# A change to a kernel

A Trainium2 kernel in raw Bass. Each change is traced through the code before it is run; then its result is given, and at the end why.

## The inputs

From the reference program:

~~~python
D_MODEL = 1024
BATCH = 1
SEQ = 256
DEPTH = 2
DEC_BATCH = 8
DEC_SEQ = 1
PAST_LEN = 2048
PAGE_SIZE = 128
N_RET_LAYERS = (DEPTH + 1) // 2
N_HG_LAYERS = DEPTH // 2
RET_HEADS = 4
RET_DK = D_MODEL // RET_HEADS
RET_DV = 2 * D_MODEL // RET_HEADS
RET_QK = RET_HEADS * RET_DK
RET_V = RET_HEADS * RET_DV
HG_EXPAND = 128
HG_HEADS = D_MODEL // HG_EXPAND
HG_DK = HG_EXPAND
HG_DV = D_MODEL // HG_HEADS
HG_W = HG_HEADS * HG_DK
D_FF = 2816
N_EXPERTS = 8
TOP_K = 2
D_FF_EXPERT = 3584
CHUNK = 64
ROPE_THETA = 10000.0
NORM_EPS = 1e-6
GN_EPS = 1e-5
kernel_name = "retnet_hgrn2_hybrid_moe_step"
F32 = jnp.float32
_drawn_inputs = setup_inputs
def setup_inputs(seed: int = 0) -> dict:
    key = jax.random.key(seed)
    ks = jax.random.split(key, 24)
    nrm = lambda k, shape, s: jax.random.normal(k, shape, F32) * s
    d = D_MODEL
    return {
        "x_prompt": nrm(ks[0], (BATCH, SEQ, d), 1.0),
        "x_sample": nrm(ks[1], (DEC_BATCH, DEC_SEQ, d), 1.0),
        "state_retention": nrm(ks[2], (N_RET_LAYERS, DEC_BATCH, RET_HEADS, RET_DK, RET_DV), 0.1),
        "state_hgrn": nrm(ks[3], (N_HG_LAYERS, DEC_BATCH, HG_HEADS, HG_DK, HG_DV), 0.5),
        "norm_mix_g": 1.0 + nrm(ks[4], (DEPTH, d), 0.02),
        "norm_ffn_g": 1.0 + nrm(ks[5], (DEPTH, d), 0.02),
        "final_norm_g": 1.0 + nrm(ks[6], (d,), 0.02),
        "ret_w_in": nrm(ks[7], (N_RET_LAYERS, d, 2 * RET_QK + 2 * RET_V), d ** -0.5),
        "ret_gn_g": 1.0 + nrm(ks[8], (N_RET_LAYERS, RET_V), 0.02),
        "ret_w_out": nrm(ks[9], (N_RET_LAYERS, RET_V, d), RET_V ** -0.5),
        "hg_w_in": nrm(ks[10], (N_HG_LAYERS, d, 4 * HG_W), d ** -0.5),
        "hg_lb_param": 1.0 + nrm(ks[11], (DEPTH, HG_W), 0.1),
        "hg_norm_g": 1.0 + nrm(ks[12], (N_HG_LAYERS, HG_HEADS * HG_DV), 0.02),
        "hg_w_out": nrm(ks[13], (N_HG_LAYERS, HG_HEADS * HG_DV, d), (HG_HEADS * HG_DV) ** -0.5),
        "ffn_w_gate": nrm(ks[14], (N_RET_LAYERS, d, D_FF), d ** -0.5),
        "ffn_w_up": nrm(ks[15], (N_RET_LAYERS, d, D_FF), d ** -0.5),
        "ffn_w_down": nrm(ks[16], (N_RET_LAYERS, D_FF, d), D_FF ** -0.5),
        "moe_router": nrm(ks[17], (N_HG_LAYERS, d, N_EXPERTS), d ** -0.5),
        "moe_w_gate": nrm(ks[18], (N_HG_LAYERS, N_EXPERTS, d, D_FF_EXPERT), d ** -0.5),
        "moe_w_up": nrm(ks[19], (N_HG_LAYERS, N_EXPERTS, d, D_FF_EXPERT), d ** -0.5),
        "moe_w_down": nrm(ks[20], (N_HG_LAYERS, N_EXPERTS, D_FF_EXPERT, d), D_FF_EXPERT ** -0.5),
    }
def setup_inputs(seed=0):
    import zlib
    import numpy as np
    out = dict(_drawn_inputs(seed))
    spreads = {}
    factors = {}
    for name, (base, spread) in spreads.items():
        noise = np.random.default_rng([zlib.crc32(name.encode()), seed]).standard_normal(out[name].shape)
        drawn = base * np.exp(spread * noise) if base else spread * noise
        out[name] = __import__('jax').numpy.asarray(drawn.astype(out[name].dtype))
    for name, factor in factors.items():
        out[name] = (out[name] * factor).astype(out[name].dtype)
    return out
~~~

## The kernel

This version passes the check below. Parts that the changes do not touch are left out, as marked.

~~~python
from contextlib import ExitStack
import numpy as np
import concourse.bass as bass
from concourse import mybir
ALU = mybir.AluOpType
ACT = mybir.ActivationFunctionType
F32 = mybir.dt.float32
F32R = mybir.dt.float32r
I32 = mybir.dt.int32
U32 = mybir.dt.uint32
AX = mybir.AxisListType
P = 128
D = 1024
KD = D // P
NP_ = 256
NS = 8
NT = NP_ + NS
PAST = 2048
RH, RDK, RDV = 4, 256, 512
# ... lines 20 to 47 left out
for _n, _w in (("ident", P), ("mean_d", P), ("eps", 2),
               ("cos", NT), ("sin", NT), ("dmask", RH * 256), ("dout", 2 * RH), ("osel", NS), ("room", 96), ("ones", P), ("col_gn", 64), ("col_hg", 64), ("hsel", NS), ("work", 4 * NT),
# ... lines 50 to 54 left out
def constants():
# ... lines 56 to 68 left out
    scale = RDK ** -0.5
    dm = np.zeros((P, RH, 2, P))
    for h in range(RH):
        dm[:, h, 0] = np.where(t >= s, np.exp(np.maximum(t - s, 0) * lg[h]), 0.0) * scale
        dm[:, h, 1] = np.exp((t + P - s) * lg[h]) * scale
    put("dmask", dm.astype(f))
    do = np.zeros((P, 2, RH))
    for st in range(2):
        for h in range(RH):
            do[:, st, h] = np.exp((NP_ - 1 - st * P - np.arange(P)) * lg[h]) * scale
# ... lines 79 to 85 left out
    put("mean_d", np.full((P, P), 1.0 / D, f))
    put("ones", np.ones((P, P), f))
    put("col_gn", np.broadcast_to(np.eye(2, 32) / RDV, (P, 2, 32)).astype(f))
# ... lines 89 to 96 left out
    va = np.ones((P, 3), f)
# ... lines 98 to 135 left out
def fills():
    order = []
    add = order.append
    for j in range(4):
        add((("xt", j), 4 + j))
    add((("xt", 4), 0))
    add((("xt", 5), 1))
    add((("xt", 6), 3))
    add((("ms", 0), 7))
    n = 0
    def tile(kind, i):
        nonlocal n
        add(((kind, i), n % 4))
        n += 1
    m = 0
    def ret_tile(kind, i):
        nonlocal m
        add(((kind, i), m % 3))
        m += 1
    def retention_fills(t):
        h, j = min(t // 8, RH), t % 8 if t < 8 * RH else t - 8 * RH
        ret_tile(*(("qk", QK_TILES[h][j]) if h < RH and j < 4 else ("v", 4 * h + j - 4) if h < RH else ("g", j)))
        if h and j == 0:
            add((("vtr", 4 * h - 1), 4))
            add((("sc", h - 1), 5))
        if h and j == 1:
            add((("kdt", h - 1), 4))
        if h and j in (2, 3):
            add((("o", h - 1, j - 2), 7 - j))
        if h and j == 4:
            add((("st", h - 1, 0), 5))
            add((("st", h - 1, 1), 4))
        if h < RH and j > 4:
            add((("vtr", 4 * h + j - 5), 4))
        if h < RH and j == 7:
            add((("kq", h), 5))
        for p in pairs_after(t):
            if p % 4 == 0:
                add((("orow", p // 4), 3))
            for u in (2 * p, 2 * p + 1):
                add((("vb", u), 6 + u % 2))
        for g in turns_after(t):
            add((("sot", g), 5))
        for name in norms_after(t, "mup", "mu", "vap", "var"):
            add((name, NORM_BANK.get(name, 5)))
    for t in range(8 * RH + 16):
        retention_fills(t)
    for kind in ("mup", "mu", "vap", "var"):
# ... lines 184 to 195 stand in the diff
    for i in range(8):
        tile("hq", i)
    for t in range(16):
        add((HG_TILE[t], t % 2))
        if 1 <= t <= 9:
            add((("itr", t - 1), (t - 1) % 2))
        if t == 10:
            for j in range(2):
                add((("srow", j), 3 - j))
        if 1 <= t <= 8:
            add((("ib", 0, t - 1), 3))
            add((("ib", 1, t - 1), 2))
        for p in products_after(t):
            for j in range(2 if p == HG_CROSS else 4):
                add(((("kt", j) if p == HG_STATE else ("cr", j) if p == HG_CROSS else ("lv", p, j)), 4 + j))
        if t == 12:
            for j in range(4):
                add((("ho", j), 4 + j))
        if t == 13:
            for j in range(2):
                add((("hs", j), 2 + j))
            add((("hvar", 0), 4))
    for h in range(HH):
        add((("hrs", h), (5, 6, 7, 4, 2, 3)[h % 6]))
    assert n % 4 == 0
    for i in range(8):
        add((("hw", i), i % 3))
        if i == 0:
            add((("lg", 0), 7))
        if i in (0, 4):
            for t in range(3):
                add((("tok", t, i // 4), 4 + t))
    add((("rk", 0), 1))
    add((("first", 0), 0))
    add((("first", 1), 7))
    count = [0] * 8
    out = {}
    for name, b in order:
        assert name not in out
        out[name] = (b, count[b])
        count[b] += 1
    return out, count
def hybrid_step(nc, ins, outs):
    FILL, BANKS = fills()
    with ExitStack() as ctx:
        def sb(name, shape, dt=F32, scope=ctx):
            return scope.enter_context(nc.sbuf_tensor(name, shape, dt))
        def sem(name):
            return ctx.enter_context(nc.semaphore(name))
# ... lines 245 to 248 left out
        with ExitStack() as mixers:
            ring = sb("ring", [P, RING * PIECE], scope=mixers)
            x_mem = sb("xT", [P, KD * NT], scope=mixers)
            arena = sb("arena", [P, 14256], scope=mixers)
            h_mem = sb("hT", [P, KD * NT], scope=mixers)
            std = sb("std", [P, NT], scope=mixers)
            rstd = sb("rstd", [P, NT], scope=mixers)
        with ExitStack() as swiglu:
# ... lines 257 to 259 left out
            sb("xT_in_swiglu", [P, KD * NT], scope=swiglu)
            hid_lo_mem = sb("hidden_low", [P, 16 * NT], F32R, scope=swiglu)
            h_parts = sb("h_parts", [P, 2 * KD * NT], F32R, scope=swiglu)
            hid_hi_mem = sb("hidden_high", [P, FT * NT], F32R, scope=swiglu)
        with ExitStack() as projections:
            sb("ring_in_projections", [P, N_SLOT * PIECE], scope=projections)
            n_lo_mem = sb("normed_low", [P, KD * NT], F32R, scope=projections)
            sb("ring_rest_in_projections", [P, (RING - N_SLOT) * PIECE - KD * NT], scope=projections)
            sb("xT_in_projections", [P, KD * NT], scope=projections)
# ... lines 269 to 272 left out
            n_hi_mem = sb("normed_high", [P, KD * NT], F32R, scope=projections)
# ... lines 274 to 279 left out
        ps = ctx.enter_context(nc.psum_tensor("ps", [P, 8, 512], F32))
# ... lines 281 to 285 left out
        ident, ones = cc("ident"), cc("ones")
# ... lines 287 to 289 left out
        col_gn = cc("col_gn").rearrange("p (h m) -> p h m", h=2)
# ... lines 291 to 293 left out
        eps_n, eps_g = cc("eps")[:, 0:1], cc("eps")[:, 1:2]
# ... lines 295 to 302 left out
        xT = part(x_mem, 0, KD, NT)
        hT = part(h_mem, 0, KD, NT)
        scratch = (HI_SLOT + 1) * PIECE
        n_hi = part(n_hi_mem, 0, KD, NT)
        n_lo = part(n_lo_mem, 0, KD, NT)
        o_hi = part(o_hi_mem, 0, 16, NT)
        o_lo = part(o_lo_mem, 0, 16, NT)
        oH_hi = part(o_hi_mem, 0, KD, NT)
        oH_lo = n_hi
        x_in = part(arena, 0, 3, D)
        vrow_mix = part(arena, 3 * D, P)[0:16]
        vrow = part(arena, 3 * D + P, P)
# ... lines 315 to 325 left out
        o_rows = part(ring, scratch + UNITS * 1024 + 1024, RDV)
        spare = N_SLOT * PIECE + KD * NT
# ... lines 328 to 333 left out
        h_hi = part(h_parts, 0, KD, NT)
        h_lo = part(h_parts, KD * NT, KD, NT)
# ... lines 336 to 340 left out
        sq_at = [part(arena, 4224, KD, NT), hT, part(arena, 4224, KD, NT)]
        fw_hi = part(ring_lo[HI_SLOT], 0, FPL, D)
# ... lines 343 to 347 left out
        i_tok = part(arena, 10496, 2, D)
# ... lines 349 to 357 left out
        zeros = part(ring, scratch + 7168, 1, D)
# ... lines 359 to 368 left out
        x_tok = part(earena, 0, 3, D)
        h_tok = part(earena, 3072, 3, D)
# ... lines 371 to 373 left out
        y_out = part(cst, CONST["ones"][0], TG, 512)
# ... lines 375 to 378 left out
        xe = part(xe_mem, 0, KD, C)
        g_group = part(hide_mem, 384, 1, 256)
        hide = [part(hide_mem, h * HB * C, HB, C) for h in range(2)]
        squares_at = [h_tok[:, 0, :], xe_mem[:, 0:D], hide_mem[:, 0:D]]
# ... lines 383 to 420 left out
        ya = part(ring, MOE_SLOT[0] * PIECE, 3, D)
        yb = part(ring, MOE_SLOT[1] * PIECE, 3, D)
        yf = x_tok
        y_scr = nc.dram_tensor("y_scr", (YROWS, D), F32)
# ... lines 425 to 439 left out
        squares = sem("squares")
# ... lines 441 to 457 left out
        fw_hi_ok = sem("dense_weights_high")
# ... lines 459 to 518 left out
        def bank(name, parts=P):
            return ps[0:parts, FILL[name][0], :]
        def filled(eng, name):
            b, k = FILL[name]
            eng.wait_ge(bank_full[b], k + 1)
        def frees(ins, name):
            ins.then_inc(bank_free[FILL[name][0]], 1)
        def freed(eng, name):
            b, k = FILL[name]
            eng.wait_ge(bank_free[b], k + 1)
# ... lines 529 to 536 left out
        for h in range(RH):
            a, b, c = 256 * h, RH * RDK + 256 * h, 2 * RH * RDK + RDV * h
            dense.append((("rwq", h), [(rwi[:, :, a:a + 256], 8, 256), (rwi[:, :, b:b + 256], 8, 256)]))
            dense.append((("rwv", h), [(rwi[:, :, c:c + RDV], 8, 512)]))
        for j in range(4):
            o = 2 * RH * RDK + RH * RDV + 512 * j
# ... lines 543 to 578 left out
        F0 = len(blocks)
# ... lines 580 to 587 left out
        F1 = len(blocks)
# ... lines 589 to 616 left out
        def block_closes(n):
            return blocks[n][7] + blocks[n][8] == DEPTH.get(blocks[n][0][0], KD)
# ... lines 619 to 625 left out
        def moe_source(e, kind, h, z):
            if kind == "d":
                rows = ins["moe_w_down"][0][bass.ds(e, 1), HALF * h:HALF * h + HALF, :]
                return rows.rearrange("e (p j) n -> p e (j n)", p=P)[:, :, PIECE * z:PIECE * z + D * moe_blocks(kind, z)]
            w = moe_g if kind == "g" else moe_u
            return w[:, bass.ds(e, 1), 2 * z:2 * z + 2, HALF * h:HALF * h + HALF]
        def moe_dest(kind, t, z):
            if kind == "d":
                return moe_piece(t)[:, 0:D * moe_blocks(kind, z)].rearrange("p (e n) -> p e n", e=1)
# ... lines 635 to 650 left out
        def _(sp):
# ... lines 652 to 678 left out
            for t in range(EP):
# ... lines 680 to 685 left out
                elif t < MRING and MOE_SLOT[t] == HI_SLOT + 2:
# ... lines 687 to 689 left out
                elif t < MRING and MOE_SLOT[t] < RING:
# ... lines 691 to 693 left out
                elif t < MRING:
# ... lines 695 to 726 left out
        def _(pool):
# ... lines 728 to 764 left out
            for c in range(ZERO_PARTS):
                consumed(pool, LAST_BLOCK[("fgu", c)])
                w = YROWS // P // ZERO_PARTS
                pool.dma_start(by_tile[:, w * c:w * c + w, :], zeros.to_broadcast([P, w, D])).then_inc(zero_stored, 16)
# ... lines 769 to 774 left out
            pool.dma_start(gfin, ins["final_norm_g"].partition_broadcast(P)).then_inc(rows_in, 16)
            freed(pool, ("lv", 4, 3))
            pool.dma_start(g_row, ins["norm_ffn_g"][1].partition_broadcast(P)).then_inc(rows_in, 16)
            filled(pool, ("hvar", 0))
            for c in range(4):
                pool.dma_start(g_group[32 * c:32 * c + 32, 0, :],
                               ins["norm_ffn_g"][1][256 * c:256 * c + 256].partition_broadcast(32)).then_inc(rows_in, 16)
            filled(pool, ("ho", 3))
            nc.gpsimd.memset(x_tok[:, 2, :], 0.0).then_inc(x_pad_ok, 1)
            pool.wait_ge(h_tok_ok, 3)
            pool.wait_ge(rows_ok, 1)
            pool.wait_ge(xe_ok, 1)
            for t in range(3):
                m = P if t < 2 else NS
                for w in range(2):
                    pool.indirect_dma_start(y_scr[:, :], bass.IndirectOffsetOnAxis(ap=rowi[0:m, w, t:t + 1], axis=0),
                                            h_tok[0:m, t, :], None).then_inc(x_scattered, 16)
            pool.wait_ge(w_seen, 32)
            for t in (2, 0, 1):
                m = P if t < 2 else NS
                for w, dst in enumerate((ya, yb)):
                    pool.indirect_dma_start(dst[0:m, t, :], None, y_scr[:, :],
                                            bass.IndirectOffsetOnAxis(ap=rowi[0:m, w, t:t + 1], axis=0))\
                        .then_inc(ya_in[t], 16)
        @block.scalar
        def _(act):
            A = nc.scalar
            steps = [0]
            def link(i):
                steps[0] += 1
                i.then_inc(act_step, 1)
                act.wait_ge(act_step, steps[0])
            act.dma_start(cst[:, 0:FIRST], ins["consts"][:, 0:FIRST]).then_inc(s_c, 16)
            act.dma_start(vrow_mix, ins["norm_mix_g"].rearrange("l (k p) -> (l k) p", p=P)).then_inc(s_mix, 16)
            act.dma_start(x_in[0:NS, 2, :], ins["x_sample"].rearrange("b s d -> (b s) d")).then_inc(x_arrived[2], 16)
            for src, r, n in ((ins["norm_ffn_g"].rearrange("l (k p) -> (l k) p", p=P), VEC["ffn"], 16),
                              (ins["ret_gn_g"].rearrange("l (k p) -> (l k) p", p=P), VEC["gn"], 16),
                              (ins["hg_norm_g"].rearrange("l (k p) -> (l k) p", p=P), VEC["hgn"], 8),
                              (ins["hg_lb_param"].rearrange("l (k p) -> (l k) p", p=P), VEC["lb"], 16)):
                act.dma_start(vrow[r - 16:r + n - 16, :], src).then_inc(s_v, 16)
            def gain_high(n, hi, k):
                A.activation(hi[:, k, :], xT[:, k, :], ACT.Copy, scale=vec[:, GAIN[n] + k:GAIN[n] + k + 1])\
                    .then_inc(h_hi_ok, 1)
# ... lines 818 to 825 stand in the diff
                else:
                    act.wait_ge(arrived[where[blocks[n][1]]], need[blocks[n][1]])
                if n >= FPL:
                    consumed(act, n - FPL)
                A.copy(block_hi(n), block_raw(n)).then_inc(fw_hi_ok, 1)
            def ahead(name):
                for n in blocks_of(name):
                    if n + FPL < NB:
                        high_part(n + FPL)
            def norm_part(kind, h):
                filled(act, (kind, h))
                frees(A.copy(std[:, :], bank((kind, h))[:, 0:NT]), (kind, h))
            def norm_square(h):
                freed(act, ("mu", h))
                A.activation(o_sq, oT[:, 4 * h:4 * h + 4, :], ACT.Square).then_inc(sq_ok, 1)
            def norm_root(h):
                filled(act, ("var", h))
                if h:
                    act.wait_ge(scaled_ok, h)
                frees(A.activation(group_std, bank(("var", h))[:, 0:NT], ACT.Sqrt, bias=eps_g), ("var", h))
            def head_high(h):
                A.copy(o_hi[:, 4 * h:4 * h + 4, :], oT[:, 4 * h:4 * h + 4, :]).then_inc(o_hi_ok, 1)
            act.wait_ge(pad_zero, 1)
            A.activation(table_mark[:, 0:1], ring[:, spare:spare + 1], ACT.Sqrt)
            act.wait_ge(s_c, 16)
            for j in (2, 3):
                filled(act, ("xt", j))
                frees(A.copy(xT[:, 4 * (j % 2):4 * (j % 2) + 4, P:2 * P],
                             bank(("xt", j)).rearrange("p (a t) -> p a t", a=4)), ("xt", j))
                if j == 3:
                    high_part(0)
            for i in (0, 2, 4, 1, 3):
                freed(act, ("xt", i))
            for c in range(4):
                square(0, c)
            freed(act, ("xt", 5))
            act.wait_ge(h_hi_ok, 4)
            for k in range(4, KD):
                gain_high(0, n_hi, k)
            for n in range(1, 3):
                high_part(n)
            root(0)
            high_part(3)
            for t in range(8 * RH + 16):
# ... lines 870 to 874 left out
                elif h < RH:
# ... lines 876 to 882 left out
                if h and j == 1:
# ... lines 884 to 887 left out
                    for st in range(2):
                        i = A.activation(kdec[:, st, :], bank(("kdt", g))[:, 256 * st:256 * st + 256], ACT.Copy,
                                         scale=dout[:, st, g:g + 1])
# ... lines 891 to 903 left out
                for p_ in pairs_after(t):
# ... lines 905 to 912 left out
                    for u in (2 * p_, 2 * p_ + 1):
                        S = unit[:, u % UNITS, :]
                        A.activation(S, S, ACT.Copy, scale=GAMMA[hd]).then_inc(unit_decayed, 1)
                for kind, hd in norms_after(t, "mup", "vap", "var"):
                    if kind == "var":
                        norm_root(hd)
                    else:
                        norm_part(kind, hd)
# ... lines 921 to 924 left out
            norm_part("mup", last)
            for n in range(W0, F0):
                if n == W0:
                    norm_square(last)
                    A.activation(table_mark[:, 0:1], eps_n, ACT.Sqrt)
                    norm_part("vap", last)
# ... lines 931 to 933 left out
                if n == F0 - 1:
                    freed(act, ("wo", 7))
                    gain_high(1, h_hi, 7)
# ... lines 937 to 939 left out
                if block_closes(n):
                    i = blocks[n][0][1]
                    if n < F0 - 1:
                        freed(act, ("wo", i))
                        gain_high(1, h_hi, i)
                    if i % 2:
                        square(1, i // 2)
            for n in range(F0, F1):
                kind, i = blocks[n][0]
                if n == F1 - 1:
                    freed(act, ("fd", i))
                    gain_high(2, n_hi, i)
                high_part(n + FPL)
                if n == F0:
# ... lines 954 to 963 left out
                if kind == "fd" and block_closes(n):
                    if n < F1 - 1:
                        freed(act, ("fd", i))
                        gain_high(2, n_hi, i)
# ... lines 968 to 1001 left out
            for t in range(16):
# ... lines 1003 to 1022 left out
                if t < HH:
                    act.wait_ge(hu_in[t % HUNITS], 16 * (t // HUNITS + 1))
                    for b in range(NS):
                        S = hunit[t % HUNITS][:, b, :]
                        d = A.activation(S, S, ACT.Copy, scale=fsmp[:, t, b:b + 1])
# ... lines 1028 to 1039 left out
                if t == 13:
# ... lines 1041 to 1048 left out
                    frees(A.activation(std8, bank(("hvar", 0))[:, 0:NT], ACT.Sqrt, bias=eps_n), ("hvar", 0))
                    A.activation(table_mark[:, 0:1], eps_n, ACT.Silu)
# ... lines 1051 to 1053 left out
            A.activation(table_mark[:, 1:2], eps_n, ACT.Sqrt)
# ... lines 1055 to 1073 left out
            for t in range(3):
                m = P if t < 2 else NS
                A.activation(std_tok[0:m, t:t + 1], sq_tok[0:m, 1, t:t + 1], ACT.Sqrt, bias=sq_bias[0:m, t:t + 1],
                             scale=1.0 / D).then_inc(std_tok_ok, 1)
            x_rows(1)
            act.wait_ge(e_in, 1)
            for t in range(3):
                i = A.activation(top2[:, t, :], top2[:, t, :], ACT.Exp, scale=rstd_tok[:, t:t + 1])
# ... lines 1082 to 1085 left out
            with act.Fori(0, rounds) as r:
                for e in range(NE):
# ... lines 1088 to 1091 left out
                    for q in range(2):
                        A.copy(y_out[64 * q:64 * q + 32], ps[64 * q + 32:64 * q + 64, b:b + TG, :]).then_inc(y_half_ok, 1)
# ... lines 1094 to 1097 left out
                    for h in range(2):
# ... lines 1099 to 1101 left out
                        A.activation(act_g, ps[:, b:b + TG, 0:GW], ACT.Silu).then_inc(gate_ok, 1)
            A.activation(red3[:, 0:1], eps_n, ACT.Sqrt)
            for t in range(TG):
# ... lines 1105 to 1108 left out
                A.copy(y_hi[:, t, :], ps[:, moe_bank(NE - 1, 4) + t, :]).then_inc(last_hi_ok, 1)
            for t in range(3):
# ... lines 1111 to 1114 left out
                A.activation(fsum[0:m, t:t + 1], fsum[0:m, t:t + 1], ACT.Sqrt, bias=eps_n[0:m], scale=1.0 / D)\
# ... lines 1116 to 1124 left out
        def _(dve):
# ... lines 1126 to 1162 left out
            def row_scale(n):
                freed(dve, ("ms", n))
                link(V.reciprocal(rstd[:, :], std[:, :]))
# ... lines 1166 to 1177 left out
            for k in range(KD):
                if k < 4:
                    V.tensor_scalar(n_hi[:, k, :], xT[:, k, :], vec[:, GAIN[0] + k:GAIN[0] + k + 1], None, ALU.mult)\
                        .then_inc(h_hi_ok, 1)
                gain_low(0, n_hi, n_lo, k)
# ... lines 1183 to 1342 left out
            for n in range(W0, F0):
# ... lines 1344 to 1355 left out
                if n == F0 - 1:
                    freed(dve, ("wo", 7))
                    for m in (6, 7):
                        gain_low(1, h_hi, h_lo, m)
                    pending = []
                low_part(n + FPL)
                if block_closes(n) and n < F0 - 1:
                    for m in pending:
                        freed(dve, ("wo", m))
                        gain_low(1, h_hi, h_lo, m)
# ... lines 1366 to 1369 left out
            for n in range(F0, F1):
                kind, i = blocks[n][0]
                if n == F0:
# ... lines 1373 to 1384 left out
                if n == F1 - 1:
                    freed(dve, ("fd", i))
                    gain_low(2, n_hi, n_lo, i)
                if n != F0:
# ... lines 1389 to 1393 left out
                if kind == "fd" and block_closes(n) and n < F1 - 1:
                    freed(dve, ("fd", i))
                    gain_low(2, n_hi, n_lo, i)
# ... lines 1397 to 1425 left out
            def operands(p):
# ... lines 1427 to 1434 left out
                elif p == HG_CROSS:
# ... lines 1436 to 1523 left out
            for i in range(8):
# ... lines 1525 to 1527 left out
                if i == 6:
                    dve.wait_ge(sq_tok_ok, 3)
                    V.tensor_scalar(sq_bias[:, 0:2], sq_tok[:, 0, 0:2], 1.0 / D, NEPS, ALU.mult, ALU.add)
                    V.tensor_scalar(sq_bias[0:NS, 2:3], sq_tok[0:NS, 0, 2:3], 1.0 / D, NEPS, ALU.mult, ALU.add)\
# ... lines 1532 to 1585 left out
            def turn_rows(rows, t0=0, t1=TG):
                return V.transpose(xe.rearrange("p k (t s) -> p t k s", t=TG)[:, t0:t1],
                                   rows[:, t0:t1].rearrange("p t (f b) -> p t b f", b=KD))
# ... lines 1589 to 1615 left out
            with dve.Fori(0, rounds) as r:
                for e in range(NE):
                    i = r * NE + e
                    b = moe_bank(e - 1, 4)
                    for q in range(2):
                        z = slice(64 * q, 64 * q + 32)
                        dve.wait_ge(y_half_ok, i * 2 + (q + 1))
                        V.tensor_tensor(y_out[z], ps[z, b:b + TG, :], y_out[z], ALU.add).then_inc(y_ok, 1)
                    for h in range(2):
# ... lines 1625 to 1627 left out
                        V.tensor_tensor(act_g, act_g, ps[:, b:b + TG, 0:GW], ALU.mult).then_inc(mult_ok, 1)
# ... lines 1629 to 1632 left out
                    for t in range(TG):
                        for c in range(4):
                            j = V.transpose(xe[32 * c:32 * c + 32, :, 32 * t:32 * t + 32],
                                            x_row[32 * t:32 * t + 32, 256 * c:256 * c + 256].rearrange("p (f b) -> p b f", b=KD))
                    j.then_inc(xe_ok, 1)
                    if e == 0:
                        dve.wait_ge(last_pos_full, r + 1)
                        for t in range(TG):
                            V.tensor_scalar(last_sel[:, t, :], ps[:, POS_BANK, 0:NT], 32.0 * t, cc("place"),
# ... lines 1642 to 1648 left out
            def late(t):
                m = P if t < 2 else NS
                dve.wait_ge(last_full, t + 1)
                V.scalar_tensor_tensor(out=yf[0:m, t, :].rearrange("p (a n) -> p a n", a=2),
                                       in0=ps[0:m, last_bank[t]:last_bank[t] + 2, :], scalar=w_slot[0:m, t:t + 1],
# ... lines 1654 to 1663 left out
            for t in range(TG):
                dve.wait_ge(last_hi_ok, t + 1)
                V.tensor_tensor(y_lo[:, t, :], ps[:, moe_bank(NE - 1, 4) + t, :], y_hi[:, t, :].bitcast(F32), ALU.subtract)\
# ... lines 1667 to 1672 left out
        def _(pe):
            def claim(name):
                b, k = FILL[name]
                if k:
                    pe.wait_ge(bank_free[b], k)
            def close(ins, name):
                ins.then_inc(bank_full[FILL[name][0]], 1)
# ... lines 1680 to 1682 left out
                    mm(bank(last)[:, 0:n], ident, cst[:, 0:n])
            def mm(out, lhsT, rhs, first=True, last=True):
                return nc.tensor.matmul(out, lhsT, rhs, start=first, stop=last)
            def turn_x(j):
                claim(("xt", j))
                for a in range(4):
                    k = 4 * (j % 2) + a
                    i = nc.tensor.transpose(bank(("xt", j))[:, P * a:P * a + P], x_in[:, j // 2, P * k:P * k + P], ident)
                close(i, ("xt", j))
            pe.wait_ge(pad_zero, 1)
            for _ in range(2):
                mm(ps[:, 3, :], ring[:, spare:spare + P], ring[:, spare:spare + 512])
            pe.wait_ge(s_c, 16)
            pe.wait_ge(x_arrived[0], 16)
            turn_x(0)
            turn_x(1)
            pe.wait_ge(x_arrived[1], 16)
            turn_x(2)
            turn_x(3)
            pe.wait_ge(x_arrived[2], 16)
            for k in range(KD):
                i = nc.tensor.transpose(bank(("xt", 4))[:, NS * k:NS * k + NS], x_in[0:NS, 2, P * k:P * k + P],
                                        ident[0:NS, 0:NS])
            close(i, ("xt", 4))
            pe.wait_ge(s_mix, 16)
            close(nc.tensor.transpose(bank(("xt", 5))[:, 0:16], vrow_mix, ident[0:16, 0:16]), ("xt", 5))
            for n in (512, 256):
                mm(ps[:, 3, 0:n], ring[:, spare:spare + P], ring[:, spare:spare + n])
            def mean_square_part(n, k):
                if k == 0:
                    claim(("ms", n))
                if k % 2 == 0:
                    pe.wait_ge(squares, 4 * n + k // 2 + 1)
                i = mm(bank(("ms", n))[:, 0:NT], cc("mean_d"), sq_at[n][:, k, :], k == 0, k == KD - 1)
                if k == KD - 1:
                    close(i, ("ms", n))
            def mean_square(n):
                for k in range(KD):
                    mean_square_part(n, k)
            def first_block(k):
                normed(0)(k)
                if k >= 2:
                    mean_square_part(0, k - 2)
# ... lines 1726 to 1731 stand in the diff
                if k0 + base == 0:
                    claim(name)
                pe.wait_ge(fw_hi_ok, n + 1)
                for k in range(k0, k1):
                    kk = base + k
                    if ready:
                        ready(kk)
                    mm(o, block_hi(n)[:, k - k0, :], x_hi[:, kk, :], kk == 0, False)
                    mm(o, block_hi(n)[:, k - k0, :], x_lo(kk) if x_lo is hid_lo else x_lo[:, kk, :], False, False)
                if between:
                    between()
                pe.wait_ge(fw_lo_ok, n + 1)
                for k in range(k0, k1):
                    i = mm(o, block_lo(n)[:, k - k0, :], x_hi[:, base + k, :], False, block_closes(n) and k == k1 - 1)
                if block_closes(n):
                    close(i, name)
                else:
                    i.then_inc(fw_used, 1)
            def normed(n_norm):
                return lambda k: pe.wait_ge(h_ready, 8 * n_norm + k + 1)
            def project(name, n_norm=None):
                for n in blocks_of(name):
                    product(n, n_hi, n_lo, None if n_norm is None else normed(n_norm))
            def first_behind_norm(n, x_hi, x_lo, n_norm):
                name = blocks[n][0]
                o = bank(name)[:, 0:NT]
                claim(name)
                pe.wait_ge(fw_hi_ok, n + 1)
                for k in range(KD):
                    pe.wait_ge(h_hi_ok, 8 * n_norm + k + 1)
                    mm(o, block_hi(n)[:, k, :], x_hi[:, k, :], k == 0, False)
                    if k < KD - 1:
                        pe.wait_ge(h_ready, 8 * n_norm + k + 1)
                        mm(o, block_hi(n)[:, k, :], x_lo[:, k, :], False, False)
                pe.wait_ge(fw_lo_ok, n + 1)
                for k in range(KD):
                    mm(o, block_lo(n)[:, k, :], x_hi[:, k, :], False, False)
                pe.wait_ge(h_ready, 8 * n_norm + KD)
                close(mm(o, block_hi(n)[:, KD - 1, :], x_lo[:, KD - 1, :], False, True), name)
            def other_vectors():
                pe.wait_ge(s_v, 64)
                claim(("xt", 6))
                n = NVEC - 16
                close(nc.tensor.transpose(bank(("xt", 6))[:, 0:n], vrow[0:n, :], ident[0:n, 0:n]), ("xt", 6))
            def to_tokens(kind, src, dst, samples=True):
                freed(pe, src)
                claim(dst)
# ... lines 1779 to 1783 left out
                close(i, dst)
            def scores(h):
                pe.wait_ge(qk_ready, 2 * (h + 1))
                claim(("sc", h))
# ... lines 1788 to 1792 left out
                close(i, ("sc", h))
            def k_rows(h):
                claim(("kdt", h))
# ... lines 1796 to 1799 left out
                close(i, ("kdt", h))
            def attend(h, j):
# ... lines 1802 to 1805 left out
                claim(("o", h, j))
# ... lines 1807 to 1811 left out
                close(i, ("o", h, j))
            def states(h):
                freed(pe, ("kdt", h))
                for j in range(2):
                    claim(("st", h, j))
# ... lines 1817 to 1819 left out
                    close(i, ("st", h, j))
            def sample_kq(h):
                pe.wait_ge(k_smp_ok, h + 1)
                pe.wait_ge(s_c2, 16)
                claim(("kq", h))
                for k in range(2):
                    i = mm(bank(("kq", h))[:, 0:NS], ones, kq_smp[:, k, :], k == 0, k == 1)
                close(i, ("kq", h))
            def sample_pair(p_):
                h, r = p_ // 4, p_ % 4
                if r == 0:
                    pe.wait_ge(q_pad_ok, h + 1)
                    claim(("orow", h))
                for c in range(2):
                    u = 2 * p_ + c
                    pe.wait_ge(unit_s[u % UNITS], 16 * (u // UNITS + 1))
                    for k in range(2):
                        a, z = 128 * (2 * k + c) + 31 * r, 32 * (2 * c + k)
                        q = q_pad[:, h % 2, :, :].rearrange("p a b -> p (a b)")[:, a:a + 32]
                        i = mm(ps[z:z + 32, FILL[("orow", h)][0], :], q, unit[:, u % UNITS, 512 * k:512 * k + 512],
                               r == 0, r == 3)
                if r == 3:
                    close(i, ("orow", h))
# ... lines 1843 to 1845 left out
                for c in range(2):
                    u = 2 * p_ + c
                    claim(("vb", u))
# ... lines 1849 to 1851 left out
                    close(i, ("vb", u))
            def sample_turn(h):
                freed(pe, ("orow", h))
                claim(("sot", h))
# ... lines 1856 to 1858 left out
                close(i, ("sot", h))
            def norm_product(kind, h):
# ... lines 1861 to 1868 left out
                if kind in ("mup", "vap"):
                    claim(name)
                    for e in range(4):
                        x = oT[:, 4 * h + e, :] if kind == "mup" else o_sq[:, e, :]
                        i = mm(ps[32 * e:32 * e + 32, FILL[name][0], 0:NT], col_gn[:, 0, :], x)
                else:
                    freed(pe, ("mup" if kind == "mu" else "vap", h))
                    claim(name)
                    i = mm(bank(name)[:, 0:NT], ones, std[:, :])
                close(i, name)
            for t in range(8 * RH + 16):
                h, j = min(t // 8, RH), t % 8 if t < 8 * RH else t - 8 * RH
                if h < RH and j < 4:
                    if t == 0:
                        product(0, n_hi, n_lo, first_block, last_squares)
                        other_vectors()
                    else:
                        project(("qk", QK_TILES[h][j]))
                elif h < RH:
                    project(("v", 4 * h + j - 4))
                else:
                    project(("g", j))
                if h and j == 0:
                    to_tokens(tmpT[:, 1, :], ("v", 4 * h - 1), ("vtr", 4 * h - 1), False)
                    scores(h - 1)
                if h and j == 1:
                    k_rows(h - 1)
                if h and j in (2, 3):
                    attend(h - 1, j - 2)
                if h and j == 4:
                    states(h - 1)
                if h < RH and j > 4:
                    i = 4 * h + j - 5
                    to_tokens(tmpT[:, i % 2, :], ("v", i), ("vtr", i), False)
                if h < RH and j == 7:
                    sample_kq(h)
                for p_ in pairs_after(t):
                    sample_pair(p_)
                for hd in turns_after(t):
                    sample_turn(hd)
                for kind, hd in norms_after(t, "mup", "mu", "vap", "var"):
                    norm_product(kind, hd)
            norm_product("mup", RH - 1)
            for n in range(W0, F0):
                ready = (lambda k: pe.wait_ge(o_ok, k // 4 + 1)) if n in (W0, W0 + 4, W0 + 8) else None
                between = (lambda: norm_product("mu", RH - 1)) if n == W0 else \
                    (lambda: norm_product("vap", RH - 1)) if n == W0 + 1 else None
                product(n, o_hi, o_lo, ready, between)
                if n == W0 + 1:
                    norm_product("var", RH - 1)
            for n in range(F0, F1):
                kind, i = blocks[n][0]
                if kind == "fd":
                    product(n, hid_hi, hid_lo, (lambda k: pe.wait_ge(hid_ok, k + 1)) if i == 0 else None)
# ... lines 1923 to 1936 stand in the diff
                h = t - 1
                if t <= 8:
                    freed(pe, ("hi", h))
                claim(("itr", h))
                o = bank(("itr", h))
                if t <= 8:
                    for a in range(2):
                        i = nc.tensor.transpose(o[:, P * a:P * a + P], itmp[:, h % 2, P * a:P * a + P], ident)
                if h:
                    freed(pe, ("ib", 1, h - 1))
                    pe.wait_ge(hq_pad_ok, h)
                    q = hq_pad[:, (h - 1) % 2, :, :].rearrange("p b n -> p (b n)")
                    for b in range(NS):
                        c, a = b % 4, 32 * b - b // 4
                        i = mm(ps[32 * c:32 * c + 32, FILL[("itr", h)][0], 256:384], q[:, a:a + 32],
                               hunit[(h - 1) % HUNITS][:, b, :], b < 4, b >= 4)
                close(i, ("itr", h))
            def sample_rows():
                freed(pe, ("itr", 8))
                for j in range(2):
                    claim(("srow", j))
                    for a in range(4):
                        i = nc.tensor.transpose(bank(("srow", j))[:, P * a:P * a + P], s_rows[:, 4 * j + a, :], ident)
                    close(i, ("srow", j))
            def spread_i(h):
                for z in range(2):
                    claim(("ib", z, h))
                    for a in range(4):
                        col = itmp[:, h % 2, NP_ + 4 * z + a:NP_ + 4 * z + a + 1].to_broadcast([P, P])
                        i = nc.tensor.transpose(bank(("ib", z, h))[:, P * a:P * a + P], col, ident)
                    close(i, ("ib", z, h))
            def attention_product(p):
                if p == 0:
                    pe.wait_ge(f_ok, 8)
                    pe.wait_ge(q_ok, 8)
                else:
                    pe.wait_ge(lev_x, p)
                if p == HG_STATE:
                    for j in range(4):
                        claim(("kt", j))
                        for a in range(4):
                            h, z = 2 * j + a // 2, a % 2
                            i = nc.tensor.transpose(bank(("kt", j))[:, P * a:P * a + P], hk[:, h, P * z:P * z + P], ident)
                        close(i, ("kt", j))
                elif p == HG_CROSS:
                    for j in range(2):
                        claim(("cr", j))
# ... lines 1984 to 1986 left out
                        close(i, ("cr", j))
                else:
                    for j in range(4):
                        name = ("lv", p, j)
                        claim(name)
                        for a in range(4):
                            h, z = 2 * j + a // 2, a % 2
                            if p >= 5:
                                m = 1 << (p - 1)
                                for s in range(0, P, 2 * m):
                                    r = P * z + s
                                    i = mm(ps[s:s + m, FILL[name][0], P * a + s + m:P * a + s + 2 * m],
# ... lines 1999 to 2002 left out
                        close(i, name)
            def state_product():
                for j in range(4):
                    freed(pe, ("kt", j))
                for j in range(2):
                    claim(("hs", j))
# ... lines 2009 to 2013 left out
                    close(i, ("hs", j))
            def head_outputs():
# ... lines 2016 to 2021 left out
                for j in range(4):
                    claim(("ho", j))
# ... lines 2024 to 2030 left out
                    close(i, ("ho", j))
            def head_squares():
                claim(("hvar", 0))
                for h in range(HH):
                    pe.wait_ge(sq_ok, RH + 1 + h // 4)
                    c = h % 4
                    i = mm(ps[32 * c:32 * c + 32, FILL[("hvar", 0)][0], 0:NT], col_hg[:, h // 4, :], osq[:, h, :], h < 4, h >= 4)
                close(i, ("hvar", 0))
# ... lines 2039 to 2054 left out
            for h in range(HH):
                claim(("hrs", h))
                close(mm(bank(("hrs", h))[:, 0:NT], hsel[:, h:h + 1].to_broadcast([P, P]), rstd8), ("hrs", h))
            def finished_logits(k):
                freed(pe, ("hw", k))
                if not k:
                    pe.wait_ge(rt_ok, 1)
                    claim(("lg", 0))
# ... lines 2063 to 2066 left out
                if k == 7:
                    close(i, ("lg", 0))
            def finished_rows(t, *ks):
                m = P if t < 2 else NS
                for k in ks:
                    name = ("tok", t, k // 4)
                    if k % 4 == 0:
                        claim(name)
                    i = nc.tensor.transpose(bank(name)[0:m, P * (k % 4):P * (k % 4) + P], xT[:, k, P * t:P * t + m], ident)
                    if k % 4 == 3:
                        close(i, name)
            for i in range(8):
                for n in blocks_of(("hw", i)):
                    product(n, oH_hi, oH_lo, (lambda k: pe.wait_ge(o_ok, RH + k + 1)) if i == 0 else None)
# ... lines 2081 to 2090 left out
            claim(("rk", 0))
            rk = bank(("rk", 0))[:, 0:32].rearrange("p (a e) -> p a e", a=4)
            for s in range(2):
                mm(rk[:, s + 1:4, :], ones, mm_[:, s:s + 1, :].to_broadcast([P, 3 - s, 8]), s == 0, False)
# ... lines 2095 to 2097 left out
            close(mm(rk[:, 3, :], ones[0:NS, :], mm_[0:NS, 2, :], False, True), ("rk", 0))
            keep_busy(("hw", 5), 512, 128)
            pe.wait_ge(sel_ok, 1)
            for t in range(TG):
                q = t // 2
                if t % 2 == 0:
                    claim(("first", q))
# ... lines 2105 to 2109 left out
                if t in (1, 2):
                    close(j, ("first", q))
# ... lines 2112 to 2119 left out
            with pe.Fori(0, rounds) as r:
                for e in range(NE):
                    n = r * NE + e
                    def rows_times(t, kind, h, z):
                        b = moe_bank(e, 2 * h + (kind == "u"))
                        for k in range(2 * z, 2 * z + 2):
                            w = moe_piece(t)[:, HALF * (k % 2):HALF * (k % 2) + HALF]
                            for g in range(TG):
                                for c in range(4):
                                    i = mm(ps[32 * c:32 * c + 32, b + g, 0:GW], xe[:, k, 32 * g:32 * g + 32],
                                           w[:, GW * c:GW * c + GW], k == 0, k == KD - 1)
                        return i
                    def last_hidden_by_group(t, z):
                        b = moe_bank(e, 4)
                        for g in range(TG):
                            for k in range(4 * z, 4 * z + moe_blocks("d", z), 2):
                                for c in range(4):
                                    a = k + c % 2
                                    w = moe_piece(t)[:, D * (a % 4) + 512 * (c // 2):D * (a % 4) + 512 * (c // 2) + 512]
                                    i = mm(ps[32 * c:32 * c + 32, b + g, :], hide[1][:, a, 32 * g:32 * g + 32], w,
# ... lines 2140 to 2143 left out
                    def hidden_times(t, h, z):
                        b = moe_bank(e, 4)
                        for k in range(4 * z, 4 * z + moe_blocks("d", z), 2):
                            for g in range(TG):
                                for c in range(4):
                                    a = k + c % 2
                                    w = moe_piece(t)[:, D * (a % 4) + 512 * (c // 2):D * (a % 4) + 512 * (c // 2) + 512]
                                    i = mm(ps[32 * c:32 * c + 32, b + g, :], hide[h][:, a, 32 * g:32 * g + 32], w,
                                           h == 0 and k == 0, h == 1 and k == HB - 2)
                        return i
                    for t, (kind, h, z) in enumerate(EXPERT):
                        if z == 0:
# ... lines 2156 to 2158 left out
                            elif (kind, h) == ("u", 0):
                                pe.wait_ge(y_ok, n * 2 + 2)
                            elif (kind, h) == ("g", 1):
                                pe.wait_ge(gate_ok, n * 2 + 1)
                            elif (kind, h) == ("u", 1):
# ... lines 2164 to 2173 left out
                        if e == 0 and t == 2 * GROUP_PIECES - 1:
                            pe.wait_ge(last_pos_ok, 1)
                            pe.wait_ge(last_sel_ok, r * TG + 1)
                            for s in range(3):
                                m = P if s < 2 else NS
                                i = mm(ps[:, POS_BANK, P * s:P * s + m], pos_wide[0:m, s, :], ident[0:m, 0:m])
                            i.then_inc(last_pos_full, 1)
            pe.wait_ge(mult_ok, last * 2 + 3)
            mm(ps[0:32, last_bank[2], 0:1], ident[:, 0:32], ident[:, 0:1])
            pe.wait_ge(last_sel_ok, rounds * TG + 1)
            mm(ps[0:32, last_bank[2], 0:1], ident[:, 0:32], ident[:, 0:1])
            def select(s, t, y):
                m = P if s < 2 else NS
                pe.wait_ge(last_hi_ok if y is y_hi else last_lo_ok, t + 1)
                for q in range(2):
                    z = slice(64 * q, 64 * q + 64)
                    i = mm(ps[0:m, last_bank[s] + q, :], last_sel[z, t, P * s:P * s + m], y[z, t, :],
# ... lines 2191 to 2207 left out
OUTPUTS = [("y_p", (1, NP_, D)), ("y_s", (NS, 1, D)), ("ret_p", (1, 1, RH, RDK, RDV)),
           ("ret_s", (1, NS, RH, RDK, RDV)), ("hg_p", (1, 1, HH, P, P)), ("hg_s", (1, NS, HH, P, P))]
def kernel(**inputs):
# ... lines 2211 to 2215 left out
    ins = {n: nc.dram_tensor("in_" + n, a.shape, mybir.dt.from_np(a.dtype), kind="ExternalInput").ap()
# ... lines 2217 to 2221 left out
~~~

## The check

Each version is built for the chip and then run in the instruction-level simulator with its race detector on. The run must end, and the outputs must be finite and agree with the reference within bounds. A version can fail by a data race, a semaphore race, a deadlock, NaN or inf, wrong values, a read of memory that it has not written, or a refusal by the build. The simulator fills memory that was never written with NaN and refuses most reads of bytes that still belong to an earlier tile.

## Change 1, to the kernel above

~~~diff
--- before.py
+++ after.py
@@ -184,12 +184,14 @@
         add(((kind, RH - 1), NORM_BANK[(kind, RH - 1)]))
     for i in range(8):
         tile("wo", i)
+    add((("mp", 1), 7))
     add((("ms", 1), 7))
     for i in range(FT):
         tile("fg", i)
         tile("fu", i)
     for i in range(8):
         tile("fd", i)
+    add((("mp", 2), 7))
     add((("ms", 2), 7))
     for i in range(8):
         tile("hf", i)
@@ -818,8 +820,11 @@
             def square(n, c):
                 A.activation(sq_at[n][:, 2 * c:2 * c + 2, :], xT[:, 2 * c:2 * c + 2, :], ACT.Square).then_inc(squares, 1)
             def root(n):
+                if n:
+                    norm_part("mp", n)
                 filled(act, ("ms", n))
-                frees(A.activation(std[:, :], bank(("ms", n))[:, 0:NT], ACT.Sqrt, bias=eps_n), ("ms", n))
+                frees(A.activation(std[:, :], bank(("ms", n))[:, 0:NT], ACT.Sqrt, bias=eps_n,
+                                   scale=RDV / D if n else 1.0), ("ms", n))
             def high_part(n):
                 if blocks[n][1] == ("rwq", 0) and blocks[n][2] == 0:
                     act.wait_ge(first_arrived[n], 16)
@@ -1726,6 +1731,19 @@
             def last_squares():
                 for k in (KD - 2, KD - 1):
                     mean_square_part(0, k)
+            def mean_square_parts(n):
+                claim(("mp", n))
+                for k in range(KD):
+                    if k % 2 == 0:
+                        pe.wait_ge(squares, 4 * n + k // 2 + 1)
+                    c = k % 4
+                    i = mm(ps[32 * c:32 * c + 32, FILL[("mp", n)][0], 0:NT], col_gn[:, 0, :], sq_at[n][:, k, :],
+                           k < 4, k >= 4)
+                close(i, ("mp", n))
+            def mean_square_sum(n):
+                freed(pe, ("mp", n))
+                claim(("ms", n))
+                close(mm(bank(("ms", n))[:, 0:NT], ones, std[:, :]), ("ms", n))
             def product(n, x_hi, x_lo, ready=None, between=None):
                 name, _, _, _, _, _, k0, k1, base = blocks[n]
                 o = bank(name)[:, 0:NT]
@@ -1923,14 +1941,16 @@
                 else:
                     if n == F0:
                         first_behind_norm(n, h_hi, h_lo, 1)
-                        mean_square(1)
+                        mean_square_parts(1)
                     else:
-                        product(n, h_hi, h_lo)
+                        product(n, h_hi, h_lo, None, (lambda: mean_square_sum(1)) if n == F0 + 1 else None)
             for a, kind in enumerate(("hf", "hq")):
                 for i in range(8):
                     if a + i == 0:
                         first_behind_norm(F1, n_hi, n_lo, 2)
-                        mean_square(2)
+                        mean_square_parts(2)
+                    elif a + i == 1:
+                        product(F1 + 1, n_hi, n_lo, None, lambda: mean_square_sum(2))
                     else:
                         project((kind, i))
             def rows_of_i(t):
~~~

### Trace

1. Hunks in order.
   - `fills()`: adds `("mp", 1)` and `("mp", 2)` to bank 7, each just before its `("ms", n)`.
   - ACT `root(n)`: for n = 1, 2 it first runs `norm_part("mp", n)` (bank 7 into `std`), and the Sqrt takes scale `RDV / D`.
   - PE: new `mean_square_parts` (four 32-row strips of bank 7, `col_gn`, `sq_at[n]`, waits on `squares`) and `mean_square_sum` (`ones` times `std`).
   - PE at F0 and F1: the parts follow the first block; the sum runs inside `product` of the next block, as `between`.

2. Arithmetic of the parts. `col_gn` is `np.eye(2, 32) / RDV`, so `col_gn[:, 0, :]` is 1/512 in column 0 and zero in the other 31. The matmul for k writes rows 32c..32c+31 with c = k % 4: row 32c gets the partition sum over 512, the rest get 0. Trips: k=0 goes to strip 0 with start; k=3 to strip 3 with start; k=4 to strip 0 without start, stop true; k=7 to strip 3 likewise. After k=7 rows 0, 32, 64 and 96 hold two chunk sums each, and the other rows hold written zeros.

3. Does the start of one strip destroy another's partial sum? The Trainium skill's PSUM page gives the cleared region as the bank times the 32-partition quadrants written. Each strip is one quadrant; k=1's start touches only rows 32..63. Each quadrant has one start, then one accumulation. Width 264 fp32 is 1056 bytes, inside a 2 KiB bank. The strips are column tiles starting at 0, 32, 64 and 96 with K=128, so no two row tiles are involved. Legal.

4. Arithmetic of the sum. `norm_part` copies all 128 rows of `bank(("mp", n))[:, 0:NT]` to `std`, all written in step 2. `ones` is 128x128 of 1.0, so each output row is the total sum over 512. The Sqrt computes sqrt(0.5 * total/512 + eps) = sqrt(total/1024 + eps), since `RDV / D` = 0.5. The bias is added after the scale, so eps is not halved. `mean_d` with scale 1.0 gave the same. For n = 0 `root` keeps scale 1.0 and no "mp", and PE still uses `mean_square_part(0, k)`. The values agree up to fp32 rounding.

5. Bank 7 counts. Let `("mp", 1)` be fill k of bank 7. `claim` waits for `bank_free[7]` >= k; `close` makes `bank_full[7]` k+1. ACT's `filled` waits for k+1, and the copy raises `bank_free[7]` to k+1. `mean_square_sum` waits through `freed` for k+1, and `claim(("ms", 1))` needs k+1, the same value. Its close gives full k+2, which `root` awaits; the Sqrt then frees to k+2, which DVE `row_scale` awaits through `freed(dve, ("ms", n))`. Does another bank-7 tenant fall between? The fills between wo and hf are `tile` fills, banks 0..3, plus these. Later waits such as `("lg", 0)` take their numbers from `FILL`, so they shift too. All names are unique.

6. Hazards on `std`. Could the new copy overwrite `std` under a reader? For n=1 the previous PE reader is `norm_product("var", RH - 1)` at W0+1, long before the mp close; MATMULs start and complete in program order, so ACT's `filled` orders it. For n=2 the previous readers are the new ms sum, covered by the ms fill, and DVE's `link(V.reciprocal(rstd[:, :], std[:, :]))` of n=1. The squares of n=2 come from ACT behind `freed(act, ("fd", i))`; the additions that free fd come after that reciprocal in DVE's stream, which `link` made complete. Closed.

7. Copy, sum, Sqrt: the matmul reads `std` after `bank_free` reached k+1, raised by the copy on completion. The Sqrt rewrites `std` only after the sum's close. Read-after-write, write-after-read and the two ACT writes are all ordered.

8. Is `std` live memory during SwiGLU? In the mixers scope it follows arena (14256) and hT (2112). In SwiGLU, after xT: 16·264 + 16·264 + 22·264 = 4224 + 4224 + 5808 = 14256, exactly arena if FT is 22 (2816/128). `std` lies beyond it. It was also written there by the former root.

9. `squares` and sources. The waits are 4n + k/2 + 1 at even k: 5..8 for n=1 and 9..12 for n=2, the former values. `square(1, i // 2)` supplies four. `sq_at[1]` is hT and `sq_at[2]` is arena; the reads sit where they did, before the ms close, so anyone waiting on ms is still behind them.

10. Deadlock at F0. PE now reaches `mean_square_sum(1)` only after the high products of F0+1. These need `claim(("fu", 0))`: tile number 9, bank 1, previous tenant wo 5, drained before the `h_ready` values that block F0 needed. They also need `fw_hi_ok` >= F0+2; at n = F0-1 ACT had reached the high part of F0-1+FPL. The prologue's `high_part(0)` through `high_part(3)` suggests FPL = 4, so F0+3 is done. ACT at n = F0 runs `high_part(F0 + FPL)`, whose `consumed(act, F0)` is met by the fg 0 close, before the parts. The low products of F0+1 come after `between` and need low parts that DVE made before the ms wait.

11. F1. hf 0 is tile 60, bank 0; hf 1 is tile 61, bank 1, previous tenant fd 5, drained. `product(F1 + 1, ...)` replaces `project(("hf", 1))`: `fw_hi` holds D = 1024 = 8·128 columns per block, so a KD-deep tile fits one block, as `first_behind_norm(F1, ...)` already assumes. The block list itself is left out. `normed` was not passed before either, and all `h_ready` waits are in the first block.
    Where ACT calls `root(1)` and `root(2)` is left out. A cycle would need ACT or DVE to await the consumption of F0+1 or F1+1 before its root or row scale. No printed line does.

12. Constants. `ones` is used later for `("rk", 0)`, and `col_hg` and `hsel` beside `col_gn` are read in `head_squares` and at hrs. `y_out` covers this region only in the MoE loop. No printed line overwrites `col_gn` before F1. The operands are F32, as in `norm_product`.

13. Weighing. No certain fault was found. The riskiest access is the `std` reuse between copy, sum and Sqrt, closed by `freed(pe, ("mp", n))` and `filled(act, ("ms", n))`. The remaining risk is a cycle through the unprinted placement of `root(2)`. The forecast is that the version passes.

Verdict before the run: it passes the check (chance of passing: 87 in 100).

### Result

The version failed with a data race.

~~~text
RaceCondition: Single-core race (core 0)
READ(ring_low_parts4) without proper synchronization with prior op WRITE(ring_low_parts4) which is Activation instruction #352, but this READ is only synchronized with Activation instructions through #348.
Prior Instruction I-1703 : ACT TensorCopy wait:S[bank_full1]>=34 out=[dt.float32r@ring_low_parts4_set+1024:[[4096, 128], [1, 1024]]] in=[dt.float32@ring_set+4224:[[28672, 128], [512, 8], [1, 128]]]  update:S[dense_weights_high]++1
Current Instruction I-9070 :  PE Matmult wait:S[dense_weights_high]>=146 out=[dt.float32@ps_set+512:[[4096, 128], [1, 264]]] in=[dt.float32r@normed_high_set:[[2112, 128], [1, 264]], dt.float32r@ring_low_parts4_set+1024:[[4096, 128], [1, 128]]] start_tensor_calc=True stop_tensor_calc=False tile_size=(128, 128) tile_position=(0, 0) 
~~~

## Trying a fix

The message shows a PE read of `block_hi(145)` (wait 146 is n + 1; offset 1024 is part 1 of four), into bank 1. That read is synchronized only through ACT #348, likely the copy of block 145. ACT #352, likely the copy of block 149 into the same part, waited on `bank_full1` >= 34, the close of the block it replaces. So one block is read again after its close. The added `elif a + i == 1:` is true twice: for a = 0, i = 1 (`hf` 1) and for a = 1, i = 0 (`hq` 0). At `hq` 0, PE repeats `product(F1 + 1, ...)` with its sum and never runs `project(("hq", 0))`. The repair must select `hf` 1 alone. The test `a + i == 0` holds only once. No other printed place has the slip.

~~~diff
--- before.py
+++ after.py
@@ -1950,5 +1950,5 @@
                         first_behind_norm(F1, n_hi, n_lo, 2)
                         mean_square_parts(2)
-                    elif a + i == 1:
+                    elif (kind, i) == ("hf", 1):
                         product(F1 + 1, n_hi, n_lo, None, lambda: mean_square_sum(2))
                     else:
~~~

The split product and `mean_square_sum(2)` now run once, and `hq` 0 gets its own block, claim and close, so no block is read after its close and the fills of banks 0, 1 and 7 match `FILL`. No semaphore or memory is added. The failing read came at `hq` 0, after both new sums in PE order, so a cycle there is unlikely. What remains is a fault in later, unprinted lines. Passing is very likely. Chance of passing: 94 in 100.

The patched version passed the check.

The run confirms that selecting hf 1 alone cures the fault; the patched version was not run on a chip. Nothing of the change is given up. "likely the copy of block 149" is false: PE had passed that block's wait, 150, at hf 5. The write waits for hf 5's close, so it is likely block 153's. "likely the copy of block 145" fails too: PE had already waited for 152 at hf 7.

## Why change 1 failed

The rule comes from the code: a wait for `n + 1` covers the high-part writes up to block n and none after it. Before the change, `project` took each tile's own blocks once, each behind its own count and before the close that lets ACT refill the part. A chip would be harmed too: the engines run unsynchronised, hq 0 is never computed, and its close on bank 0 is missing (the consequence was not run, likely a hang).

The trace in hindsight. Step 11 went wrong with "`product(F1 + 1, ...)` replaces `project(("hf", 1))`". It took `a + i == 1` to name one trip and never ran the outer loop's second value. The neighbouring `a + i == 0` is unique, which a sum of 1 is not. The same oversight makes step 1 incomplete, since it places the sum only in the block after F1.

It also spoils the bookkeeping of step 5: on the second trip PE would close `("hf", 1)` and `("ms", 2)` again, so `bank_full` on banks 1 and 7 would run one ahead of `FILL`, while `("hq", 0)` on bank 0 is never closed. Step 11's search for a cycle looked only at the consumption of F0+1 and F1+1, so it missed that absent close. Step 13's "No certain fault was found" falls with these. Step 7 holds only for the first run of each sum: at hq 0 the second `mean_square_sum(2)` waits for a count of `("mp", 2)` that was reached long before, so nothing in that wait makes it read the copy in `std` rather than what the Sqrt later writes there. Steps 2, 3, 4 and 8 stand on recount; step 6 rests in part on left-out lines of the Vector engine's stream.

To carry over. When a new branch in a nested loop tests a sum of the loop indices, list every index pair that meets it, and check that each block is consumed and each bank fill closed exactly once.
